# A change to a kernel

A Trainium2 kernel in raw Bass. Each change is traced through the code before it is run; then its result is given, and at the end why.

## The inputs

From the reference program:

~~~python
D_MODEL = 1024
BATCH = 1
SEQ = 512
DEPTH = 1
GRID_W = 64
HEAD_DIM = 64
ATTN_HEADS = 8
ATTN_KV_HEADS = 2
ATTN_GROUP = ATTN_HEADS // ATTN_KV_HEADS
ROPE_THETA = 10000.0
Q_BLOCK = 128
HGRN_HEADS = 8
HGRN_KEY_DIM = 64
HGRN_VAL_DIM = 64
HGRN_CHUNK = 32
ATTN_WIDTH = ATTN_HEADS * HEAD_DIM
KV_WIDTH = ATTN_KV_HEADS * HEAD_DIM
HGRN_KW = HGRN_HEADS * HGRN_KEY_DIM
HGRN_VW = HGRN_HEADS * HGRN_VAL_DIM
D_FF = 2816
NORM_EPS = 1e-6
IN_SPLITS = (ATTN_WIDTH, KV_WIDTH, KV_WIDTH, HGRN_KW, HGRN_KW, HGRN_KW, HGRN_VW, HGRN_VW, D_MODEL, D_MODEL)
IN_WIDTH = 3 * KV_WIDTH + ATTN_WIDTH - KV_WIDTH + 3 * HGRN_KW + 2 * HGRN_VW + 2 * D_MODEL
kernel_name = "hybrid_gqa_axial_hgrn2_macaron"
_drawn_inputs = setup_inputs
def setup_inputs(seed: int = 0) -> dict:
    key = jax.random.key(seed)
    ks = jax.random.split(key, 20)
    f32 = jnp.float32
    def w(k, shape, fan_in):
        return jax.random.normal(k, shape, f32) * (fan_in ** -0.5)
    def gain(k, shape):
        return 1.0 + 0.02 * jax.random.normal(k, shape, f32)
    return {
        "x": jax.random.normal(ks[0], (BATCH, SEQ, D_MODEL), f32),
        "ffn1_norm_g": gain(ks[1], (DEPTH, D_MODEL)),
        "ffn1_w_gate": w(ks[2], (DEPTH, D_MODEL, D_FF), D_MODEL),
        "ffn1_w_up": w(ks[3], (DEPTH, D_MODEL, D_FF), D_MODEL),
        "ffn1_w_down": w(ks[4], (DEPTH, D_FF, D_MODEL), D_FF),
        "mix_norm_g": gain(ks[5], (DEPTH, D_MODEL)),
        "w_in": w(ks[6], (DEPTH, D_MODEL, IN_WIDTH), D_MODEL),
        "q_norm_g": gain(ks[7], (DEPTH, HEAD_DIM)),
        "k_norm_g": gain(ks[8], (DEPTH, HEAD_DIM)),
        "hgrn_lb_logits": 0.1 * jax.random.normal(ks[9], (2, DEPTH + 1, HGRN_KW), f32),
        "hgrn_out_norm_g": gain(ks[10], (DEPTH, HGRN_VW)),
        "w_branch_attn": w(ks[11], (DEPTH, ATTN_WIDTH, D_MODEL), ATTN_WIDTH),
        "w_branch_hgrn": w(ks[12], (DEPTH, HGRN_VW, D_MODEL), HGRN_VW),
        "w_out": w(ks[13], (DEPTH, D_MODEL, D_MODEL), D_MODEL),
        "ffn2_norm_g": gain(ks[14], (DEPTH, D_MODEL)),
        "ffn2_w_gate": w(ks[15], (DEPTH, D_MODEL, D_FF), D_MODEL),
        "ffn2_w_up": w(ks[16], (DEPTH, D_MODEL, D_FF), D_MODEL),
        "ffn2_w_down": w(ks[17], (DEPTH, D_FF, D_MODEL), D_FF),
        "final_norm_g": gain(ks[18], (D_MODEL,)),
    }
def setup_inputs(seed=0):
    import zlib
    import numpy as np
    out = dict(_drawn_inputs(seed))
    spreads = {}
    factors = {'ffn1_norm_g': 5.869,
     'mix_norm_g': 5.759,
     'q_norm_g': 8.0,
     'k_norm_g': 8.0,
     'hgrn_lb_logits': 8.0,
     'hgrn_out_norm_g': 8.0,
     'ffn2_norm_g': 7.548,
     'final_norm_g': 2.91}
    for name, (base, spread) in spreads.items():
        noise = np.random.default_rng([zlib.crc32(name.encode()), seed]).standard_normal(out[name].shape)
        drawn = base * np.exp(spread * noise) if base else spread * noise
        out[name] = __import__('jax').numpy.asarray(drawn.astype(out[name].dtype))
    for name, factor in factors.items():
        out[name] = (out[name] * factor).astype(out[name].dtype)
    return out
~~~

## The kernel

This version passes the check below. Parts that the changes do not touch are left out, as marked.

~~~python
from contextlib import ExitStack
import numpy as np
import concourse.bass as bass
from concourse import mybir
F32 = mybir.dt.float32
F32R = mybir.dt.float32r
I32 = mybir.dt.int32
U32 = mybir.dt.uint32
ALU = mybir.AluOpType
ACT = mybir.ActivationFunctionType
AX = mybir.AxisListType
P = 128
D, S, FF = 1024, 512, 2816
HD = 64
NH, NKV = 8, 2
HH = 8
CHUNK = 32
SUPER = 2 * CHUNK
NSUP = S // SUPER
EPS = 1e-6
ROOT_D = D ** -0.5
KT = D // P
FT = FF // P
ST = S // P
UW = KT * P
DW = FT // 2 * P
RAW_SLOTS, W_SLOTS, AHEAD = 2, 4, 3
PAIRS = HH // 2
# ... lines 29 to 46 left out
TILES = 2 * PAIRS
SCRATCH = 2048
ITEMS = 4 * ST
MIX_CONSTS = [("cos", S), ("sin", S), ("keep", S), ("mask", 2 * P), ("head_mean", P)]
MIX_COLS = sum(w for _, w in MIX_CONSTS)
def build(nc, xT_in, up1, down1, proj, gates, branch, wout, up2, down2, mix_const, small_const, gains, gain_row, lb_logits, x_spill, out):
    with ExitStack() as ctx:
        def sb(name, shape, dt=F32):
            return ctx.enter_context(nc.sbuf_tensor(name, shape, dt))
        def sem(name):
            return ctx.enter_context(nc.semaphore(name))
        small = sb("small", [P, 2 * P])
        ones, ident = small[:, 0:P], small[:, P:2 * P]
        gain = sb("gain", [P, 40])
        fac = sb("fac", [P, 2, NSUP, 2])
        gq8 = sb("gq8", [P, 1])
        lbl = sb("lbl", [P, 2, HH])
        lb, one_minus_lb, lb_minus_one = (sb(n, [P, HH]) for n in ("lb", "one_minus_lb", "lb_minus_one"))
# ... lines 65 to 78 left out
        sq = sb("sq", [P, S])
# ... lines 80 to 84 left out
        def at(name, kib, shape, dt=F32):
            n = 4 * int(np.prod(shape[1:]))
            assert kib * 1024 + n <= REGION, name
            return nc.alloc_sbuf_tensor_at(name, shape, dt, offset=region_at + int(kib * 1024))
# ... lines 89 to 94 left out
        forget = at("forget", 0, [P, HH, S])
        yb = at("yb", 0, [P, 2 * PAIRS, S], F32R)
        ya_hi, ya_lo = at("ya_hi", 16, [P, 4, S], F32R), at("ya_lo", 24, [P, 4, S], F32R)
        hq, hgate = at("hq", 32, [P, 4, S]), at("hgate", 40, [P, 4, S])
        v_h = at("v_h", 48, [P, ST, S])
        consts = at("consts", 56, [P, MIX_COLS])
# ... lines 101 to 105 left out
        qk = at("qk", 64, [P, 5, S])
        v_a = at("v_a", 74, [P, ST, P])
        prob = at("prob", 76, [P, 2, S])
        prob_t = at("prob_t", 80, [P, 2, ST, P])
        q_cos = prob
        q_swap = [at("q_swap0", 16, [P, S]), at("q_swap1", 18, [P, S])]
        v_tmp = at("v_tmp", 85, [P, S])
        q_sq, q_ms, q_rs, q_t = (at(n, 87 + 2 * i, [P, S]) for i, n in enumerate(("q_sq", "q_ms", "q_rs", "q_t")))
        silu_tmp = [q_sq, q_ms, q_rs, q_t]
        k_in = [at("k_in0", 64, [P, S]), sq_sum]
        b_cum = [at("b_cum0", 66, [P, S]), at("b_cum1", 68, [P, S])]
        q_pad = [at("q_pad0", 78, [P, 7, S])[:, 0:7:6, :], xT[:, 6:8, :]]
# ... lines 118 to 124 stand in the diff
        decay = [at("decay0", 104, [P, S])[:], at("decay1", 106, [P, S])[:]]
        spare = at("spare", 108, [P, 1, S])
        o_ms, o_rs = at("o_ms", 92, [P, S]), at("o_rs", 94, [P, S])
        o_t = at("o_t", 56, [P, S])
        o_u = at("o_u", 58, [P, S])
        m_hi, m_lo = at("m_hi", 66, [P, KT, S], F32R), at("m_lo", 48, [P, KT, S], F32R)
        places = {"x": xT, "hq": hq, "hgate": hgate, "spare": spare, "k_in0": k_in[0][:].unsqueeze(1),
                  "k_in1": k_in[1][:].unsqueeze(1)}
        gate_at = [places[name][:, n, :] for name, n in GATE_PLACES]
        ps = ctx.enter_context(nc.psum_tensor("ps", [P, 8, S], F32))
        UP_BANKS, RES_BANKS, MEAN_BANK, Y_BANKS = (0, 2), 4, 6, (6, 7)
        XT_BANKS, TOK_BANKS = (4, 5, 7), (4, 0)
# ... lines 137 to 148 left out
        vt_done, vn_done = sem("vt_done"), sem("vn_done")
# ... lines 150 to 153 left out
        s_done, nm_done, p_done, pt_done = sem("s_done"), sem("nm_done"), sem("p_done"), sem("pt_done")
        pta_done, ptb_done, pv_done = sem("pta_done"), sem("ptb_done"), sem("pv_done")
        inv_done, pn_done, yahi_done, yalo_done = sem("inv_done"), sem("pn_done"), sem("yahi_done"), sem("yalo_done")
        fs_done, sl_done, sil_done = sem("fs_done"), sem("sl_done"), sem("sil_done")
        k_done, lf_done, b_done = sem("k_done"), sem("lf_done"), sem("b_done")
        d1_done, d3_done = sem("d1_done"), sem("d3_done")
        fd_done, fac_done, kfar_done, qfar_done = sem("fd_done"), sem("fac_done"), sem("kfar_done"), sem("qfar_done")
        e5_done = sem("e5_done")
# ... lines 162 to 170 stand in the diff
        br_read, m_done, mhi_done, mlo_done = sem("br_read"), sem("m_done"), sem("mhi_done"), sem("mlo_done")
        xt_done, xtok_done, grow_loaded = sem("xt_done"), sem("xtok_done"), sem("grow_loaded")
        tok_done, res_done, tsq_done, tgain_done = sem("tok_done"), sem("res_done"), sem("tsq_done"), sem("tgain_done")
        tv_done, tln_done, ty_done, trs_done = sem("tv_done"), sem("tln_done"), sem("ty_done"), sem("trs_done")
# ... lines 175 to 181 stand in the diff
        block = ctx.enter_context(nc.Block())
        last = UNITS - 1
        @block.sync
        def _(sp):
            def x_part(n):
                sp.dma_start(xT[:, n, :], xT_in[:, n, :]).then_inc(x_loaded[n], 16)
            def weight_part(i, h):
                part = slice(PART * h, PART * (h + 1))
                done = raw_loaded[i] if h == PARTS - 1 else part_loaded[h][i]
                sp.dma_start(raw[:, i, part], up1[i, :, part]).then_inc(done, 16)
            sp.dma_start(gain[:], gains).then_inc(const_loaded, 16)
# ... lines 193 to 196 left out
            for h in (2, 3):
                for i in range(FIRST_UNITS):
# ... lines 199 to 203 left out
            for i in range(FIRST_UNITS):
                sp.wait_ge(first_lo, FIRST_UNITS * (PARTS - 1) + i + 1)
                sp.dma_start(raw[:, i, 0:UW], up1[2 + i, :, :]).then_inc(raw_loaded[i], 16)
# ... lines 207 to 231 left out
            sp.wait_ge(out_stored, 16 * 2 * ST)
        @block.gpsimd
        def _(pool):
            nc.gpsimd.memset(g_lo[:, 0, :].bitcast(F32), 0.0).then_inc(warm_ready, 1)
            def accumulate(first, a):
                pool.wait_ge(sq_done, a + 1)
                if first:
                    nc.gpsimd.tensor_copy(sq_sum[:], sq[:]).then_inc(sum_done, 1)
                else:
                    pool.wait_ge(sum_done, a)
                    nc.gpsimd.tensor_tensor(sq_sum[:], sq_sum[:], sq[:], ALU.add).then_inc(sum_done, 1)
# ... lines 243 to 245 left out
            for d in range(2):
                nc.gpsimd.memset(decay[d], 0.0).then_inc(zero_done, 1)
            for masked in sc_m:
                nc.gpsimd.memset(masked[:], 0.0).then_inc(zero_done, 1)
            pool.wait_ge(mix_loaded, 16)
            for m in range(5):
                pool.wait_ge(qn_done, m + 1)
                if m >= 2:
# ... lines 254 to 274 stand in the diff
            def query(u):
                pool.wait_ge(e1_done, u + 1)
                pool.wait_ge(sil_done, u // 2 + 1)
                nc.gpsimd.tensor_tensor(q_sc[:], q_sc[:], hq[:, u // 2, :], ALU.mult).then_inc(qs_done, 1)
                pool.wait_ge(qs_done, u + 1)
                pool.wait_ge(fac_done, u + 1)
                late = 1 - u % 2
                nc.gpsimd.tensor_tensor(kq_far[:, :, late, :], supers(q_sc[:])[:, :, CHUNK * late:CHUNK * (late + 1)],
# ... lines 283 to 323 stand in the diff
            pool.wait_ge(grow_loaded, 16)
            for t in range(ST):
                pool.wait_ge(tsq_done, t + 1)
                nc.gpsimd.tensor_tensor(x_tok[:, t, 0:S], x_tok[:, t, 0:S], out_gain[:, 0:S], ALU.mult).then_inc(tgain_done, 1)
        @block.scalar
        def _(act):
            A = nc.scalar.activation
            for i in range(FIRST_UNITS):
                act.dma_start(raw[:, i, 0:PART], up1[i, :, 0:PART]).then_inc(part_loaded[0][i], 16)
            nc.scalar.preload_act_table_set("natural_log_exp_and_others")
            act.dma_start(xT[:, 1, :], xT_in[:, 1, :]).then_inc(x_loaded[1], 16)
            act.dma_start(raw[:, 0, PART:2 * PART], up1[0, :, PART:2 * PART]).then_inc(part_loaded[1][0], 16)
            act.dma_start(xT[:, 3, :], xT_in[:, 3, :]).then_inc(x_loaded[3], 16)
            act.sem_inc(unit_done, W_CREDIT)
            act.sem_inc(hi_done, FIRST_UNITS)
            def split_hi(cst, it=0, width=None):
# ... lines 340 to 345 left out
                A(w_hi[:, cst % 4, 0:width], raw[:, cst % 2, 0:width], ACT.Copy).then_inc(hi_done, 1)
            def x_tile(r, it, q, split):
# ... lines 348 to 351 left out
                A(sq[:], xT[:, n, :], ACT.Square).then_inc(sq_done, 1)
                if split:
                    A(h_hi[:, n, :], xT[:, n, :], ACT.Copy,
                      scale=gain[:, bass.ds(8 * r + n, 1)]).then_inc(hh_done, 1)
            def x_to_tokens(groups):
                for g in groups:
                    act.wait_ge(xt_done, g + 1)
                    A(x_tok[:, g // 2, S * (g % 2):S * (g % 2 + 1)], ps[:, XT_BANKS[g % 3], :], ACT.Copy).then_inc(xtok_done, 1)
            def down_tokens():
# ... lines 361 to 364 left out
                for t in range(ST):
                    act.wait_ge(res_done, t + 1)
                    A(xT[:, 2 + t, :], x_tok[:, t, 0:S], ACT.Square, scale=ROOT_D, accum_out=tok_sum[:, t, 0:1]).then_inc(tsq_done, 1)
                    for u in range(FT // 2 + 3 * t, min(FT, FT // 2 + 3 * t + 3)):
                        split_hi(base + u + AHEAD)
                for t in range(ST):
                    act.wait_ge(res_done, ST + t + 1)
# ... lines 372 to 375 left out
                    act.wait_ge(tsq_done, ST + t + 1)
                    A(tok_y[:, t:t + 1], tok_sum[:, t, 1:2], ACT.Ln, bias=tok_b[:, t:t + 1]).then_inc(tln_done, 1)
                    act.wait_ge(tln_done, t + 1)
                    A(tok_y[:, t:t + 1], tok_y[:, t:t + 1], ACT.Exp, scale=-0.5).then_inc(ty_done, 1)
                    act.wait_ge(trs_done, t + 1)
                    act.wait_ge(tgain_done, t + 1)
                    A(x_tok[:, t, 0:S], x_tok[:, t, 0:S], ACT.Copy, scale=tok_y[:, t:t + 1]).then_inc(out_act, 1)
                act.wait_ge(out_act, ST)
                act.dma_start(out[ST - 1, :, 0:S], x_tok[:, ST - 1, 0:S]).then_inc(out_stored, 16)
# ... lines 385 to 463 left out
            def normalize_probs(q):
                act.wait_ge(inv_done, q + 1)
                for a in range(2):
                    A(prob[:, a, :], prob[:, a, :], ACT.Copy, scale=inv_sum[:, q, a:a + 1]).then_inc(pn_done, 1)
            def y_hi(t):
                act.wait_ge(pv_done, 4 * t + 4)
                A(ya_hi[:, t, :], ps[:, Y_BANKS[t % 2], :], ACT.Copy).then_inc(yahi_done, 1)
            def sigmoids():
                act.wait_ge(proj_read, len(PROJ) + BANK_CREDIT)
                for j in range(HH):
                    A(forget[:, j, :], forget[:, j, :], ACT.Sigmoid).then_inc(fs_done, 1)
                    if j >= 4:
                        act.wait_ge(sil_done, j - 3)
                    A(silu_tmp[j % 4][:], (hq, hgate)[j // 4][:, j % 4, :], ACT.Sigmoid).then_inc(sl_done, 1)
# ... lines 478 to 483 left out
            for i, (kind, t) in enumerate(PROJ):
# ... lines 485 to 487 left out
                if 3 <= i <= 7:
# ... lines 489 to 492 left out
                    A(q_ms[:], ps[:, 4, :], ACT.Copy, bias=EPS).then_inc(qeps_done, 1)
# ... lines 494 to 496 left out
                    A(q_rs[:], q_rs[:], ACT.Exp, scale=-0.5).then_inc(qr_done, 1)
# ... lines 498 to 503 left out
                if kind in ("ak", "aq"):
# ... lines 505 to 508 left out
                    A(q_sq[:], qk[:, m, :], ACT.Square).then_inc(qsq_done, 1)
                w = V_TILES.get(i - 1)
                if w is not None:
                    act.wait_ge(vt_done, w + 1)
                    vt = ps[:, 7, :].rearrange("p (a b) -> p a b", b=P)
                    A(v_a[:] if w == 0 else v_h[:, :, P * (w - 1):P * w], vt, ACT.Copy).then_inc(vn_done, 1)
                q = i - FIRST_ITEM
                if q >= 6 and q % 4 == 2:
                    y_hi(q // 4 - 1)
                if q >= 1:
                    prob_t_copy(q - 1)
                if 0 <= q < ITEMS:
# ... lines 521 to 527 stand in the diff
                if u == 0:
                    act.wait_ge(pv_done, ITEMS)
                    act.wait_ge(zero_done, 4)
                if u:
                    act.wait_ge(sc_done, u)
                b, first, end = b_cum[u % 2], (1, 0)[u % 2], (SUPER - 1, 0)[u % 2]
                A(q_sc[:], k_sc[u % 2][:], ACT.Exp).then_inc(e1_done, 1)
                if u >= 2:
                    act.wait_ge(state_done, u - 1)
                act.wait_ge(fd_done, u + 1)
                A(fac[:, u % 2, :, :], fac[:, u % 2, :, :], ACT.Exp).then_inc(fac_done, 1)
                n = slice(first, first + NSUP - 1)
                ends = b[:].rearrange("p (n c) -> p n c", c=SUPER)[:, n, end]
                A(decay[u % 2].rearrange("p (e n) -> p e n", n=NSUP)[:, :, n],
                  ends.unsqueeze(1).to_broadcast([P, HD, NSUP - 1]), ACT.Exp).then_inc(e5_done, 1)
                act.wait_ge(e1_done, u + 1)
                A(k_sc[u % 2][:], k_sc[u % 2][:], ACT.Exp, scale=-1.0).then_inc(e2_done, 1)
# ... lines 545 to 548 left out
            def norm_exp(t):
                act.wait_ge(oms_done, t + 1)
                A(o_ms[:], ps[:, 6, :], ACT.Copy, bias=EPS).then_inc(oeps_done, 1)
                act.wait_ge(oeps_done, t + 1)
# ... lines 553 to 558 stand in the diff
            def keys_to_sbuf(u):
                act.wait_ge(kt_done, u + 1)
                if u:
                    act.wait_ge(con_done, u)
                A(k_nat[:], ps[:, 6, :], ACT.Copy).then_inc(kn_done, 1)
            def outputs_to_sbuf(t):
                act.wait_ge(o_done, 2 * t + 2)
                if t:
                    act.wait_ge(on_done, t)
                for a, rows in enumerate(head_rows):
                    out = o_t[rows, :].rearrange("p (j b c) -> p j b c", b=2, c=P)
                    for b, from_rows in enumerate(head_rows):
                        A(out[:, :, b, :], ps[from_rows, 7, 2 * P * a:2 * P * (a + 1)].rearrange("p (j c) -> p j c", c=P),
                          ACT.Copy).then_inc(ocp_done, 1)
                act.wait_ge(ocp_done, 4 * t + 4)
                A(o_ms[:], o_t[:], ACT.Square).then_inc(osq_done, 1)
# ... lines 575 to 586 left out
            for u in range(TILES):
                for g in GATES_TILE[u][:1]:
                    split_hi(gate_base + g + AHEAD)
                if u + 2 < TILES:
                    log_f(u + 2)
                if u and u % 2 == 0:
                    norm_exp(u // 2 - 1)
                if u + 1 < TILES:
# ... lines 595 to 606 stand in the diff
            split_hi(gate_base + GATES_LAST[1] + AHEAD)
            base = BASE["branch"]
            for n in range(KT):
                split_hi(base + n + AHEAD)
# ... lines 611 to 615 left out
                A(m_hi[:, n, :], gate_at[2 * n], ACT.Copy).then_inc(mhi_done, 1)
# ... lines 617 to 621 left out
            def wout_body(it):
                for q in range(4):
                    n = 4 * it + q
                    split_hi(base + q + AHEAD, it, UW)
# ... lines 626 to 631 left out
        def _(dve):
            V = nc.vector
            seq = [0]
            def link(ins):
                seq[0] += 1
                ins.then_inc(dve_seq, 1)
                dve.wait_ge(dve_seq, seq[0])
            def tt(out, a, b, op):
                return V.tensor_tensor(out, a, b, op)
            def stt(out, a, s, b, op0, op1):
                return V.scalar_tensor_tensor(out, a, s, b, op0, op1)
            def split_lo(cst, it=0, width=None):
# ... lines 644 to 648 left out
                tt(w_lo[:, cst % 4, 0:width], raw[:, cst % 2, 0:width], w_hi[:, cst % 4, 0:width].bitcast(F32),
                   ALU.subtract).then_inc(lo_done, 1)
            def newton(y, v, tmp):
                link(tt(tmp, y, y, ALU.mult))
                link(stt(tmp, tmp, -0.5, v, ALU.mult, ALU.mult))
                return stt(y, tmp, 1.5, y, ALU.add, ALU.mult)
            def rms_factor(m):
# ... lines 656 to 658 left out
                stt(rs[:], rs_t[:], 1.5, rs[:], ALU.add, ALU.mult).then_inc(rs_done, 1)
                dve.wait_ge(rs_done, m + 1)
            def h_tile(r, it, q):
                n = 2 * it + q
                dve.wait_ge(hh_done, 8 * r + n + 1)
                stt(h_lo[:, n, :], xT[:, n, :], gain[:, bass.ds(8 * r + n, 1)], h_hi[:, n, :].bitcast(F32),
                    ALU.mult, ALU.subtract).then_inc(h_done, 1)
# ... lines 666 to 742 left out
            dve.sem_inc(lo_done, RAW_CREDIT + FIRST_UNITS)
            for s in (gate_read, up_read, x_done, proj_read, br_read):
                dve.sem_inc(s, BANK_CREDIT)
            def first_parts(h):
                part = slice(PART * h, PART * (h + 1))
                for i in range(FIRST_UNITS):
                    dve.wait_ge(first_hi, FIRST_UNITS * h + i + 1)
                    tt(w_lo[:, i, part], raw[:, i, part], w_hi[:, i, part].bitcast(F32), ALU.subtract).then_inc(first_lo, 1)
            def first_sum(n):
                dve.wait_ge(sq_done, n + 1)
                dve.wait_ge(sum_done, n)
                tt(sq_sum[:], sq_sum[:], (sq, un)[n % 2][:], ALU.add).then_inc(sum_done, 1)
# ... lines 755 to 766 left out
            def y_lo(t):
                dve.wait_ge(yahi_done, t + 1)
                tt(ya_lo[:, t, :], ps[:, Y_BANKS[t % 2], :], ya_hi[:, t, :].bitcast(F32), ALU.subtract).then_inc(yalo_done, 1)
# ... lines 770 to 772 left out
            def attention_step(q):
                if 0 <= q - 1 < ITEMS:
                    dve.wait_ge(pt_done, 2 * q)
                    V.tensor_copy(prob_t[:, 1, :, :].rearrange("p a b -> p (a b)"), ps[:, 5, :]).then_inc(ptb_done, 1)
                if 0 <= q < ITEMS:
                    for a in range(2):
                        dve.wait_ge(s_done, 2 * q + 1 + a)
                        V.reduce_max(neg_max[:, q, a:a + 1], ps[:, 2 + a, :], AX.X, negate=True).then_inc(nm_done, 1)
            def lower_bound():
                dve.wait_ge(lb_loaded, 16)
                link(tt(lb[:], lbl[:, 0, :], lbl[:, 1, :], ALU.max))
                tt(lbt[:, 0, :], lbl[:, 0, :], lb[:], ALU.subtract)
                tt(lbt[:, 1, :], lbl[:, 1, :], lb[:], ALU.subtract).then_inc(lb_ready, 1)
                V.tensor_scalar(gq8[:], gain[:, 32:33], HD ** -0.5, None, ALU.mult)
                dve.wait_ge(lb_exp, 1)
                link(tt(lb[:], lbt[:, 0, :], lbt[:, 1, :], ALU.add))
                link(V.reciprocal(lb[:], lb[:]))
                link(tt(lb[:], lb[:], lbt[:, 0, :], ALU.mult))
                link(V.tensor_scalar(one_minus_lb[:], lb[:], -1.0, 1.0, ALU.mult, ALU.add))
# ... lines 792 to 799 stand in the diff
                    lower_bound()
                if 3 <= i <= 7:
                    m = i - 3
                    dve.wait_ge(qr_done, m + 1)
                    link(newton(q_rs[:], q_ms[:], q_t[:]))
                    stt(qk[:, m, :], qk[:, m, :], gain[:, 33:34] if m == 0 else gq8[:], q_rs[:],
                        ALU.mult, ALU.mult).then_inc(qn_done, 1)
                    dve.wait_ge(qn_done, m + 1)
                if 0 <= i - FIRST_ITEM - 1 < ITEMS:
# ... lines 809 to 819 left out
                dst = {"av": v_tmp[:], "hi": v_tmp[:], "ak": qk[:, 0, :], "aq": qk[:, min(1 + t, 4), :], "hf": forget[:, t, :],
                       "hq": hq[:, t % 4, :], "hg": hgate[:, t % 4, :]}[kind]
                dve.wait_ge(unit_done, base + i + 1 + W_CREDIT)
                tt(dst, ps[:, i % 2, :], rs[:], ALU.mult).then_inc(proj_read, 1)
                if 4 <= i <= 8:
# ... lines 825 to 827 left out
                    link(tt(q_t[:], q_swap[m % 2][:], c["sin"], ALU.mult))
                    dve.wait_ge(cos_done, m + 1)
                    tt(qk[:, m, :], q_cos[:, m % 2, :], q_t[:], ALU.add).then_inc(rope_done, 1)
# ... lines 831 to 835 left out
            def gate_evac(g):
# ... lines 837 to 839 left out
                tt(gate_at[g], ps[:, g % 2, :], rs[:], ALU.mult).then_inc(proj_read, 1)
            chunks = lambda t: t.rearrange("p (n c) -> p n c", c=CHUNK)
            supers = lambda t: t.rearrange("p (n c) -> p n c", c=SUPER)
            def cumulate(u):
                b, turn = b_cum[u % 2], slice(None, None, -1 if u % 2 else 1)
                dve.wait_ge(lf_done, u + 1)
                V.tensor_tensor_scan(b[:, turn], c["keep"], forget[:, u, turn], 0.0, ALU.mult, ALU.add).then_inc(b_done, 1)
                dve.wait_ge(b_done, u + 1)
# ... lines 848 to 863 stand in the diff
                tt(yb[:, 2 * t + 1, :], o_u[:], yb[:, 2 * t, :].bitcast(F32), ALU.subtract).then_inc(yblo_done, 1)
                dve.wait_ge(yblo_done, t + 1)
# ... lines 866 to 871 stand in the diff
                tt(kq_far[:, :, par, :], supers(k_sc[par][:])[:, :, CHUNK * par:CHUNK * (par + 1)],
                   fac[:, par, :, par].unsqueeze(2).to_broadcast([P, NSUP, CHUNK]), ALU.mult).then_inc(kfar_done, 1)
            def query_from_edge(u):
                dve.wait_ge(e4_done, u + 1)
# ... lines 876 to 879 left out
                for a, rows in enumerate(head_rows):
                    tt(q_pad[u % 2][rows, a, :], b_cum[u % 2][rows, :], hq[rows, u // 2, :], ALU.mult).then_inc(qe_done, 1)
            def mask_scores(u):
# ... lines 883 to 886 left out
                V.copy_predicated(sc_m[d][:].rearrange("p a (j b) -> p (a j) b", b=P),
                                  c["mask"][:, P * d:P * (d + 1)].bitcast(U32).unsqueeze(1).to_broadcast([P, 2 * ST, P]),
                                  ps[:, 2:4, :].rearrange("p a (j b) -> p (a j) b", b=P)).then_inc(scm_done, 1)
            def scan_states(u):
                dve.wait_ge(con_done, u + 1)
# ... lines 892 to 896 left out
                V.tensor_tensor_scan(flat[:, turn], decay[u % 2][:, turn], con[:, turn], 0.0, ALU.mult, ALU.add).then_inc(state_done, 1)
            g0, g1 = GATES_ATTN
            dve.wait_ge(s_done, 2 * ITEMS)
# ... lines 900 to 917 left out
            dve.wait_ge(zero_done, 4)
# ... lines 919 to 967 left out
        def _(pe):
            T = nc.tensor
            def product(bank, slot, tiles, moving_hi, moving_lo, first_wait=None, start=True, stop=True, off=0):
                for j in range(tiles):
# ... lines 972 to 976 left out
                    ins = T.matmul(ps[:, bank, :], w_lo[:, slot, cols], moving_hi(j), start=False,
# ... lines 978 to 988 left out
            def x_transposes(g):
# ... lines 990 to 992 left out
                for i in range(4):
                    ins = T.transpose(ps[:, XT_BANKS[g % 3], P * i:P * (i + 1)], xT[:, 4 * half + i, P * t:P * (t + 1)], ident)
                ins.then_inc(xt_done, 1)
            def token_products(t, half, slot, kp, last=False):
                rows = slice(P * t, P * (t + 1))
                for i in range(2):
# ... lines 999 to 1003 left out
                    ins = T.matmul(ps[:, bank, :], g_hi[:, j, rows], w_lo[:, slot, cols], start=False, stop=end)
                return ins
            def down_tokens():
                base, half_units = BASE["down2"], FT // 2
                pe.wait_ge(xtok_done, 2 * ST)
                for half in range(2):
# ... lines 1010 to 1012 left out
                    for kp in range(half_units - (2 if half else 0)):
# ... lines 1014 to 1017 left out
                        for t in range(ST):
                            ins = token_products(t, half, cst % 4, kp)
# ... lines 1020 to 1025 left out
            def first_pair():
                banks = UP_BANKS
                for j in range(KT):
# ... lines 1029 to 1038 left out
                    for i, bank in enumerate(banks):
                        if new:
                            pe.wait_ge(first_lo, FIRST_UNITS * h + i + 1)
                        ins = T.matmul(ps[:, bank, :], w_lo[:, i, cols], h_hi[:, j, :], start=False, stop=j == KT - 1)
# ... lines 1043 to 1087 left out
            def scores(q):
# ... lines 1089 to 1091 left out
                for a in range(2):
                    if q:
                        pe.wait_ge(p_done, 2 * q - 1 + a)
                    rows = slice(HD * a, HD * (a + 1))
                    T.matmul(ps[:, 2 + a, :], qk[rows, 1 + t, P * qt:P * (qt + 1)], qk[rows, 0, :],
                             start=True, stop=True).then_inc(s_done, 1)
            def prob_transposes(q):
                for a, ev in ((0, pta_done), (1, ptb_done)):
# ... lines 1100 to 1102 left out
                    for j in range(ST):
                        ins = T.transpose(ps[:, 4 + a, P * j:P * (j + 1)], prob[:, a, P * j:P * (j + 1)], ident)
                    ins.then_inc(pt_done, 1)
            def weighted(q):
# ... lines 1107 to 1109 left out
                if q == 4:
                    pe.wait_ge(vn_done, 5)
# ... lines 1112 to 1115 left out
                for j in range(ST):
                    for a in range(2):
                        rows = slice(HD * a, HD * (a + 1))
                        ins = T.matmul(ps[rows, Y_BANKS[t % 2], P * qt:P * (qt + 1)], v_a[:, j, rows], prob_t[:, a, j, :],
                                       start=j == 0, stop=j == ST - 1)
                ins.then_inc(pv_done, 1)
# ... lines 1122 to 1128 left out
            for i, (kind, t) in enumerate(PROJ):
# ... lines 1130 to 1138 left out
                if w is not None:
                    pe.wait_ge(proj_read, i + BANK_CREDIT)
                    if w:
                        pe.wait_ge(vn_done, w)
                    for j in range(ST):
                        ins = T.transpose(ps[:, 7, P * j:P * (j + 1)], v_tmp[:, P * j:P * (j + 1)], ident)
                    ins.then_inc(vt_done, 1)
                if 2 <= i <= 6:
# ... lines 1147 to 1150 left out
                    T.matmul(ps[:, 4, :], c["head_mean"], q_sq[:], start=True, stop=True).then_inc(qms_done, 1)
# ... lines 1152 to 1166 left out
            for q, g in zip(range(len(PROJ) - FIRST_ITEM, ITEMS + 3), GATES_ATTN):
                gate_unit(g)
                items(q)
            for g in GATES_SILU:
                gate_unit(g)
            def mean_square(t):
                pe.wait_ge(osq_done, t + 1)
                pe.wait_ge(kn_done, min(2 * t + 3, TILES))
                T.matmul(ps[:, 6, :], c["head_mean"], o_ms[:], start=True, stop=True).then_inc(oms_done, 1)
            def key_transposes(u):
                pe.wait_ge(ke_done, u + 1)
                if u >= 3 and u % 2:
                    pe.wait_ge(oeps_done, u // 2)
                if u:
                    pe.wait_ge(kn_done, u)
                for j in range(ST):
                    ins = T.transpose(ps[:, 6, P * j:P * (j + 1)], k_end[:, P * j:P * (j + 1)], ident)
                ins.then_inc(kt_done, 1)
            def chunk_scores(u):
                pe.wait_ge(qs_done, u + 1)
                pe.wait_ge(ks_done, u + 1)
                if u:
                    pe.wait_ge(scm_done, u)
                for j in range(ST):
                    cols = slice(P * j, P * (j + 1))
                    for a, rows in enumerate(head_rows):
                        T.matmul(ps[:, 2 + a, cols], k_sc[u % 2][rows, cols], q_sc[rows, cols], start=True, stop=True)
                pe.wait_ge(kfar_done, u + 1)
                pe.wait_ge(qfar_done, u + 1)
                early, late = u % 2, 1 - u % 2
                for n in range(NSUP):
                    s0 = SUPER * (n % 2) + CHUNK * early
                    cols = slice(SUPER * n + CHUNK * late, SUPER * n + CHUNK * (late + 1))
                    for a, rows in enumerate(head_rows):
                        ins = T.matmul(ps[s0:s0 + CHUNK, 2 + a, cols], kq_far[rows, n, early, :], kq_far[rows, n, late, :],
                                       start=True, stop=True)
# ... lines 1203 to 1216 stand in the diff
                pe.wait_ge(scm_done, u + 1)
                pe.wait_ge(qe_done, 2 * u + 2)
                pe.wait_ge(state_done, u + 1)
                if d == 0 and t:
                    pe.wait_ge(ocp_done, 4 * t)
                for j0 in (0, 2):
                    for a in range(2):
                        h = 2 * t + a
                        for b, rows in enumerate(head_rows):
                            T.matmul(ps[rows, 7, 2 * P * a + HD * j0:2 * P * a + HD * j0 + P], v_h[:, j0 + b, HD * h:HD * (h + 1)],
                                     sc_m[d][:, a, P * (j0 + b):P * (j0 + b + 1)], start=d == 0 and j0 == 0 and a == 0, stop=False)
                    for i in range(2):
                        for b, rows in enumerate(head_rows):
                            n = 2 * (j0 + b) + i
                            if n == (NSUP - 1 if d else 0):
                                continue
                            out = ps[rows, 7, :].rearrange("p (a j c) -> p a j c", a=2, c=SUPER)[:, :, j0 + i, :]
                            ins = T.matmul(out, state[d][:, :, n + 1 if d else n - 1], q_pad[d][:, :, SUPER * n:SUPER * (n + 1)],
                                           start=False, stop=d == 1 and n >= NSUP - 3)
                ins.then_inc(o_done, 1)
# ... lines 1237 to 1276 left out
def kernel(**inputs):
# ... lines 1278 to 1295 left out
    at, start = {}, 0
    for name, width in (("aq", NH * HD), ("ak", P), ("av", P), ("hq", S), ("ff", S), ("fb", S), ("hi", S), ("hg", S),
                        ("ga", D), ("gb", D)):
        at[name] = start
# ... lines 1300 to 1330 left out
    same = p[:, None] // SUPER == p[None] // SUPER
# ... lines 1332 to 1348 left out
~~~

## The check

Each version is built for the chip and then run in the instruction-level simulator with its race detector on. The run must end, and the outputs must be finite and agree with the reference within bounds. A version can fail by a data race, a semaphore race, a deadlock, NaN or inf, wrong values, a read of memory that it has not written, or a refusal by the build. The simulator fills memory that was never written with NaN and refuses most reads of bytes that still belong to an earlier tile.

## Change 1, to the kernel above

~~~diff
--- before.py
+++ after.py
@@ -118,7 +118,6 @@
         k_sc = [at("k_sc0", 70, [P, S]), at("k_sc1", 72, [P, S])]
         q_sc, k_end = at("q_sc", 74, [P, S]), at("k_end", 76, [P, S])
         k_nat = sq
-        v_exp = [at("v_exp0", 88, [P, ST, HD, 2]), at("v_exp1", 80, [P, ST, HD, 2])]
         kq_far = at("kq_far", 82, [P, NSUP, 2, CHUNK])
         state = [at("state0", 84, [P, HD, NSUP]), at("state1", 86, [P, HD, NSUP])]
         sc_m = [at("sc_m0", 96, [P, 2, S]), at("sc_m1", 100, [P, 2, S])]
@@ -162,9 +161,10 @@
         e1_done, e2_done, e3_done, e4_done = sem("e1_done"), sem("e2_done"), sem("e3_done"), sem("e4_done")
         qs_done, ks_done, ke_done, qe_done = sem("qs_done"), sem("ks_done"), sem("ke_done"), sem("qe_done")
         sc_done, scm_done, kt_done, kn_done = sem("sc_done"), sem("scm_done"), sem("kt_done"), sem("kn_done")
-        zero_done, vexp_done, con_done, state_done = sem("zero_done"), sem("vexp_done"), sem("con_done"), sem("state_done")
+        zero_done, con_done, state_done = sem("zero_done"), sem("con_done"), sem("state_done")
         o_done, osq_done, oms_done = sem("o_done"), sem("osq_done"), sem("oms_done")
         ocp_done, pad_zeroed = sem("ocp_done"), sem("pad_zeroed")
+        oy_done, og_done = sem("oy_done"), sem("og_done")
         oeps_done, or_done, on_done, ybhi_done, yblo_done = (sem(n) for n in (
             "oeps_done", "or_done", "on_done", "ybhi_done", "yblo_done"))
         spilled, x_back, sgate_done = sem("spilled"), sem("x_back"), sem("sgate_done")
@@ -175,7 +175,7 @@
         out_dve, out_act, out_stored = sem("out_dve"), sem("out_act"), sem("out_stored")
         part_loaded = [[sem(f"part_loaded{i}{h}") for i in range(2)] for h in range(3)]
         first_hi, first_lo, warm_ready = sem("first_hi"), sem("first_lo"), sem("warm_ready")
-        FIRST_UNITS, PARTS, PART, WARM, WARM_BANK = 2, 4, UW // 4, 8, 7
+        FIRST_UNITS, PARTS, PART, WARM, WARM_BANK = 2, 4, UW // 4, 11, 7
         PART_BEHIND = [1, 3, 4]
         RAW_CREDIT, W_CREDIT, BANK_CREDIT = RAW_SLOTS, W_SLOTS, 2
         head_rows = (slice(0, HD), slice(HD, P))
@@ -254,21 +254,17 @@
                     pool.wait_ge(rope_done, m - 1)
                 nc.gpsimd.tensor_tensor(q_cos[:, m % 2, :], qk[:, m, :], c["cos"], ALU.mult).then_inc(cos_done, 1)
             supers = lambda t: t.rearrange("p (n c) -> p n c", c=SUPER)
-            def key(u):
-                pool.wait_ge(fs_done, u + 1)
-                if u == 0:
-                    pool.wait_ge(s_done, 2 * ITEMS)
-                if u >= 2:
-                    pool.wait_ge(ks_done, u - 1)
-                nc.gpsimd.tensor_scalar(k_in[u % 2][:], forget[:, u, :], lb_minus_one[:, u:u + 1], one_minus_lb[:, u:u + 1],
-                                        ALU.mult, ALU.add).then_inc(k_done, 1)
             def to_end(u):
                 pool.wait_ge(b_done, u + 1)
+                b3 = supers(b_cum[u % 2][:])
+                if u >= 2:
+                    pool.wait_ge(kfar_done, u - 1)
+                upper, lower = (b3[:, :, 16:33:16], b3[:, :, 32:49:16]) if u % 2 else (b3[:, :, 31:48:16], b3[:, :, 15:32:16])
+                nc.gpsimd.tensor_tensor(fac[:, u % 2, :, :], upper, lower, ALU.subtract).then_inc(fd_done, 1)
                 if u == 0:
                     pool.wait_ge(pt_done, 2 * ITEMS)
                 else:
                     pool.wait_ge(kt_done, u)
-                b3 = supers(b_cum[u % 2][:])
                 end = b3[:, :, 0 if u % 2 else SUPER - 1]
                 nc.gpsimd.tensor_tensor(supers(k_end[:]), end.unsqueeze(2).to_broadcast([P, NSUP, SUPER]), b3,
                                         ALU.subtract).then_inc(d3_done, 1)
@@ -283,41 +279,29 @@
                                         fac[:, u % 2, :, late].unsqueeze(2).to_broadcast([P, NSUP, CHUNK]), ALU.mult).then_inc(qfar_done, 1)
             def key_to_end(u):
                 pool.wait_ge(e3_done, u + 1)
+                pool.wait_ge(k_done, u + 1)
                 nc.gpsimd.tensor_tensor(k_end[:], k_end[:], k_in[u % 2][:], ALU.mult).then_inc(ke_done, 1)
-            def values(p):
-                if p:
-                    pool.wait_ge(con_done, 2 * p)
-                else:
-                    pool.wait_ge(vn_done, 5)
-                    pool.wait_ge(sil_done, HH)
-                    pool.wait_ge(pv_done, ITEMS)
-                shape = [P, ST, HD, 2]
-                for a in range(2):
-                    h = 2 * p + a
-                    nc.gpsimd.tensor_tensor(v_exp[a][:], v_h[:, :, HD * h:HD * (h + 1)].unsqueeze(3).to_broadcast(shape),
-                                            gain[:, 38:40].unsqueeze(1).unsqueeze(1).to_broadcast(shape),
-                                            ALU.mult).then_inc(vexp_done, 1)
+            def gate_outputs(t):
+                pool.wait_ge(osq_done, t + 1)
+                pool.wait_ge(sil_done, HH)
+                nc.gpsimd.tensor_tensor(o_t[:], o_t[:], hgate[:, t, :], ALU.mult).then_inc(og_done, 1)
             pool.wait_ge(spilled, 16)
             nc.gpsimd.memset(q_pad[1], 0.0).then_inc(pad_zeroed, 1)
-            key(0)
-            key(1)
             pool.wait_ge(sil_done, HH)
             pool.wait_ge(pt_done, 2 * ITEMS)
             nc.gpsimd.memset(q_pad[0], 0.0).then_inc(pad_zeroed, 1)
             to_end(0)
             query(0)
             key_to_end(0)
-            values(0)
             to_end(1)
             for u in range(TILES - 1):
                 query(u + 1)
                 key_to_end(u + 1)
-                if u + 2 < TILES:
-                    key(u + 2)
-                if u % 2:
-                    values(u // 2 + 1)
+                if u and u % 2 == 0:
+                    gate_outputs(u // 2 - 1)
                 if u + 2 < TILES:
                     to_end(u + 2)
+            gate_outputs(PAIRS - 1)
             pool.wait_ge(mean_done, 2)
             for n in range(KT):
                 accumulate(n == 0, 16 + n)
@@ -521,7 +505,14 @@
                     exp_scores(q)
             gate_base = BASE["gates"]
             def log_f(u):
-                act.wait_ge(k_done, u + 1)
+                if u >= 2:
+                    act.wait_ge(ks_done, u - 1)
+                    act.wait_ge(ke_done, u - 1)
+                else:
+                    act.wait_ge(s_done, 2 * ITEMS)
+                act.wait_ge(fs_done, u + 1)
+                A(k_in[u % 2][:], forget[:, u, :], ACT.Identity, bias=one_minus_lb[:, u:u + 1],
+                  scale=lb_minus_one[:, u:u + 1]).then_inc(k_done, 1)
                 A(forget[:, u, :], forget[:, u, :], ACT.Ln, bias=lb[:, u:u + 1], scale=one_minus_lb[:, u:u + 1]).then_inc(lf_done, 1)
             def exponentials(u):
                 act.wait_ge(d1_done, u + 1)
@@ -553,6 +544,8 @@
                 A(o_rs[:], o_ms[:], ACT.Ln).then_inc(act_seq, 1)
                 act.wait_ge(act_seq, 5 + t + 1)
                 A(o_rs[:], o_rs[:], ACT.Exp, scale=-0.5).then_inc(or_done, 1)
+                act.wait_ge(or_done, t + 1)
+                A(o_u[:], o_rs[:], ACT.Square).then_inc(oy_done, 1)
             def yb_hi(t):
                 act.wait_ge(on_done, t + 1)
                 A(yb[:, 2 * t, :], o_u[:], ACT.Copy).then_inc(ybhi_done, 1)
@@ -595,12 +588,12 @@
                     keys_to_sbuf(u + 1)
                 for g in GATES_TILE[u][1:]:
                     split_hi(gate_base + g + AHEAD)
+                if u % 2:
+                    outputs_to_sbuf(u // 2)
                 if u + 2 < TILES:
                     exponentials(u + 2)
                 if u and u % 2 == 0:
                     yb_hi(u // 2 - 1)
-                if u % 2:
-                    outputs_to_sbuf(u // 2)
             split_hi(gate_base + GATES_LAST[0] + AHEAD)
             norm_exp(PAIRS - 1)
             yb_hi(PAIRS - 1)
@@ -792,8 +785,11 @@
                 link(V.tensor_scalar(lb_minus_one[:], lb[:], -1.0, None, ALU.add))
             def silu(j):
                 dve.wait_ge(sl_done, j + 1)
-                dst = (hq, hgate)[j // 4][:, j % 4, :]
-                tt(dst, dst, silu_tmp[j % 4][:], ALU.mult).then_inc(sil_done, 1)
+                if j < 4:
+                    tt(hq[:, j, :], hq[:, j, :], silu_tmp[j][:], ALU.mult).then_inc(sil_done, 1)
+                else:
+                    stt(hgate[:, j - 4, :], hgate[:, j - 4, :], gain[:, 30 + j:31 + j], silu_tmp[j - 4][:],
+                        ALU.mult, ALU.mult).then_inc(sil_done, 1)
             base = BASE["proj"]
             for i, (kind, t) in enumerate(PROJ):
                 if i == 2:
@@ -848,16 +844,12 @@
                 b3 = chunks(b[:])
                 mid = b3[:, :, CHUNK // 2 if u % 2 else CHUNK // 2 - 1]
                 tt(chunks(k_sc[u % 2][:]), b3, mid.unsqueeze(2).to_broadcast([P, 2 * NSUP, CHUNK]), ALU.subtract).then_inc(d1_done, 1)
-                b6 = supers(b[:])
-                if u % 2:
-                    tt(fac[:, 1, :, :], b6[:, :, 16:33:16], b6[:, :, 32:49:16], ALU.subtract).then_inc(fd_done, 1)
-                else:
-                    tt(fac[:, 0, :, :], b6[:, :, 31:48:16], b6[:, :, 15:32:16], ALU.subtract).then_inc(fd_done, 1)
             def normalize(t):
-                dve.wait_ge(or_done, t + 1)
-                link(newton(o_rs[:], o_ms[:], o_u[:]))
-                link(stt(o_t[:], o_t[:], gain[:, 34 + t:35 + t], o_rs[:], ALU.mult, ALU.mult))
-                tt(o_u[:], o_t[:], hgate[:, t, :], ALU.mult).then_inc(on_done, 1)
+                dve.wait_ge(oy_done, t + 1)
+                link(stt(o_u[:], o_u[:], -0.5, o_ms[:], ALU.mult, ALU.mult))
+                link(stt(o_rs[:], o_u[:], 1.5, o_rs[:], ALU.add, ALU.mult))
+                dve.wait_ge(og_done, t + 1)
+                tt(o_u[:], o_t[:], o_rs[:], ALU.mult).then_inc(on_done, 1)
                 dve.wait_ge(on_done, t + 1)
             def yb_lo(t):
                 dve.wait_ge(ybhi_done, t + 1)
@@ -866,6 +858,7 @@
             def query_key(u):
                 par = u % 2
                 dve.wait_ge(e2_done, u + 1)
+                dve.wait_ge(k_done, u + 1)
                 tt(k_sc[par][:], k_sc[par][:], k_in[par][:], ALU.mult).then_inc(ks_done, 1)
                 dve.wait_ge(ks_done, u + 1)
                 dve.wait_ge(fac_done, u + 1)
@@ -1203,14 +1196,17 @@
                 ins.then_inc(sc_done, 1)
             def contributions(u):
                 pe.wait_ge(kn_done, u + 1)
-                pe.wait_ge(vexp_done, u // 2 * 2 + 2)
+                if u == 0:
+                    pe.wait_ge(vn_done, 5)
                 if u >= 2:
                     pe.wait_ge(state_done, u - 1)
-                for j in range(ST):
+                for n in range(NSUP):
+                    j, tokens = n // 2, head_rows[n % 2]
                     for a, rows in enumerate(head_rows):
-                        ins = T.matmul(ps[rows, 4 + u % 2, :].rearrange("p (e n) -> p e n", n=NSUP)[:, :, 2 * j:2 * j + 2],
-                                       k_nat[:, P * j + HD * a:P * j + HD * (a + 1)],
-                                       v_exp[a][:, j, :, :], start=True, stop=True)
+                        h = u // 2 * 2 + a
+                        ins = T.matmul(ps[rows, 4 + u % 2, :].rearrange("p (e n) -> p e n", n=NSUP)[:, :, n],
+                                       k_nat[tokens, P * j + HD * a:P * j + HD * (a + 1)],
+                                       v_h[tokens, j, HD * h:HD * (h + 1)], start=True, stop=True)
                 ins.then_inc(con_done, 1)
             def outputs(u):
                 t, d = u // 2, u % 2
~~~

### Trace

1. The hunks in order.
 - `v_exp` (88 and 80 KiB) goes; `vexp_done` goes; `oy_done` and `og_done` arrive; `WARM` goes from 8 to 11.
 - Pool: `key` is removed; `to_end` also writes `fac` and increments `fd_done`; `key_to_end` waits on `k_done`; `values` is replaced by `gate_outputs`, which writes `o_t`.
 - Scalar: `log_f` writes `k_in`; `norm_exp` writes `o_u`; `outputs_to_sbuf` moves ahead of `exponentials`.
 - Vector: `silu` folds in gain columns; `cumulate` loses `fac`; `normalize` is rewritten; `query_key` waits on `k_done`.
 - Tensor: `contributions` multiplies 64-row slices of `k_nat` and `v_h` into banks 4 and 5.

2. `v_exp` and `vexp_done`. The users were `values` and `contributions`, and both are rewritten, so no printed use remains. With `values` went waits on `con_done`, `vn_done` 5, `sil_done` and `pv_done`. `vn_done` 5 reappears in `contributions(0)`. `pv_done` remains in `exponentials(0)`, ahead of `e1_done`, hence ahead of `k_sc`, `kq_far` and `k_end` being finished. `WARM` only lengthens a count whose loop is not printed.

3. `fac` on Pool. For u=0 and 1 the slots are fresh. For u=2, `pool.wait_ge(kfar_done, u - 1)` asks for 1, which is `query_key(0)` having read `fac[:, 0]`. The other reader, `query(0)`, is an earlier Pool instruction, covered by Pool's own wait on `qs_done` 2 in `query(1)`, which comes before `to_end(2)`. Could `b_cum` be changed in place before Pool reads it? `exponentials(u)` waits on `fd_done` u+1, and the unprinted `e4_done` write sits with the later exponentials; `d3_done` comes after the `fac` subtract in Pool order. The slices agree with the removed ones: odd 16:33:16 minus 32:49:16, even 31:48:16 minus 15:32:16.

4. `k_in` on Scalar. `Identity` with scale `lb_minus_one` and bias `one_minus_lb` equals the old mult and add. For u=0 the old content of `k_in0` is `qk`, whose score reads end at `s_done` 2*ITEMS, which is waited on. For u=2, `ks_done` 1 and `ke_done` 1 cover both readers of slot 0, `query_key(0)` and `key_to_end(0)`. For u=7, both ask for 6, covering u=5. Is `lb_minus_one` written in time? `lower_bound` links it before later `proj_read` increments, and `sigmoids` waits for all of those. The Ln that overwrites `forget` is issued after the read on the same engine, with no wait between the two. New readers wait on `k_done` u+1.

5. A cycle through `log_f`? At Scalar trip u, `log_f(u + 2)` needs `ke_done` u+1. `key_to_end(u)` needs `e3_done` u+1, from `exponentials(u)`, issued two trips earlier. There is no cycle on the printed lines.

6. `outputs_to_sbuf` ahead of `exponentials`. In trip 1 Scalar waits for `o_done` 2, thus `outputs(1)`, which wants `scm_done` 2, `qe_done` 4 and `state_done` 2. All of them belong to tile 1, whose exponentials come before trip 0. Whether the Tensor or Vector loop puts tile 3 work ahead of that is in lines left out, so this is not counted.
 Pool trip 2 runs `gate_outputs(0)`, needing `osq_done` 1, supplied by Scalar trip 1; then `to_end(4)`, which Scalar needs for `exponentials(4)` in trip 2. Its `kt_done` 4 needs `key_transposes(3)`, which needs `oeps_done` 1, given by `norm_exp(0)` early in trip 2. That chain closes. The last, `gate_outputs(3)`, needs `osq_done` 4 from trip 7.

7. Normalization. `norm_exp` puts y squared in `o_u` after `or_done`; Vector forms -0.5·y²·v, adds 1.5 and multiplies by y, the same Newton step. `oy_done` t+1 gates it. Pool's `o_t` multiply waits on `osq_done`, so the Square has read `o_t`; Vector waits on `og_done`. `outputs_to_sbuf(t)` waits on `on_done` t before rewriting `o_t`. Gain columns: `30 + j` for j=4..7 gives 34..37, the old `34 + t`.
 Can Scalar overwrite `o_u` while `yb_lo(t-1)` still reads it? `on_done` alone does not cover that reader. The printed `dve.wait_ge(yblo_done, t + 1)` holds Vector at the end of `yb_lo`; if the mask for tile 2t+1 is issued after it, `scm_done` to `o_done` to `osq_done` to `oms_done` orders the write. The Vector loop is left out, so this stays open and carries little weight.

8. `contributions`, values first. For u=0, n=0: j=0, tokens 0:64; n=1: j=0, tokens 64:128; n=7: j=3, tokens 64:128. Each product is K=64, M=64, N=64, written to columns e*8+n. All 512 columns of both partition halves get written over n=0..7. Superchunk n is exactly 64 tokens, so the sums equal those the masked `v_exp` gave. `start=True` clears bits only, and nothing accumulates here, so the values survive.

9. Same block, as array placement. The Trainium skill's TensorE page says the row tile comes from the operands' start partition and the column tile from the output's. Now the issue order for u=0, bank 4:
 - n=0, a=0: row tile 0, output partitions 0:64.
 - n=0, a=1: row tile 0, output partitions 64:128.
 - n=1, a=0: row tile 64, output partitions 0:64.
 - n=1, a=1: row tile 64, output partitions 64:128.
 The first and third write quadrants 0 and 1 of bank 4 from different row tiles. The second and fourth do so in quadrants 2 and 3. Is there a wait between them? The only waits, `kn_done`, `vn_done` and `state_done`, stand before the loop, and the only increment is on the last product.

10. Does queue order settle it? The PSUM page says different row tiles may not access one bank at the same time, that software must synchronize them, and that two such TensorE writes into one bank × quadrant raise the collision. The TensorE page adds that matmuls on distinct row groups run concurrently, starting about 4 ns apart. In-order start and finish therefore does not separate these writes. Disjoint columns do not help, because the collision is per bank × quadrant.

11. Is the pairing avoided elsewhere in print? `chunk_scores` reads `k_sc[u % 2][rows, cols]` into bank `2 + a`, so each row tile has its own bank; `kq_far` and `scores` do likewise. `outputs` and `weighted` contract over all 128 partitions, the former through a zero-padded `q_pad`. The removed `v_exp`, with its two-column mask, also kept the contraction at 128 rows. The changed loop is the one printed place where two row tiles alternate on a single bank, in all 8 tiles, 7 alternations each.

12. Weighing. The scalar, Pool and Vector moves close on printed waits, apart from the Ln over `forget`, the `o_u` overwrite and the loop orders that lie in unprinted lines. The row-tile conflict in banks 4 and 5 is present on every schedule from u=0, before any `o_u` reuse. The forecast is a PSUM bank conflict, reported as a race, met first in `contributions(0)` between n=0 and n=1. The doubt is whether the detector models two Tensor writes this way; if it does not, the version should pass.

Verdict before the run: it fails with a data race (chance of passing: 32 in 100).

### Result

The version failed with a data race.

~~~text
PsumBankConflict: PSUM bank conflict (core 0): PE WRITE(ps) and the earlier PE WRITE(ps) both use PSUM bank 4, partitions 0-31, and nothing orders them: the earlier instruction is PE instruction #2683 and engine PE is only synchronized with PE instructions through #2658. PSUM collision: two Tensor Engine matmuls from different row tiles (stationary operands at SBUF partitions 0 and 64, tiling mode 64x64) write the same PSUM bank quadrant (partitions 0-63 and 0-63) without ordering. The PE array runs different row tiles of one tiling mode concurrently; on trn2 this is NRT error 1004 (PSUM_COLLISION) at 4 or more fp32 columns per matmul and silently wrong sums at 1-2 columns.
Prior Instruction I-5266 :  PE Matmult wait:S[vn_done]>=5 out=[dt.float32@ps_set+2048:[[4096, 64], [8, 64]]] in=[dt.float32@v_h_62_set:[[2048, 64], [1, 64]], dt.float32@sq_set:[[512, 64], [1, 64]]] start_tensor_calc=True stop_tensor_calc=True tile_size=(64, 64) tile_position=(0, 0) 
Current Instruction I-5268 :  PE Matmult out=[dt.float32@ps_set+2049:[[4096, 64], [8, 64]]] in=[dt.float32@v_h_62_set+131072:[[2048, 64], [1, 64]], dt.float32@sq_set+32768:[[512, 64], [1, 64]]] start_tensor_calc=True stop_tensor_calc=True tile_size=(64, 64) tile_position=(64, 0) 
~~~

## Trying a fix

Steps 9 and 10 found this fault. I-5266 is n=0, a=0 of `contributions(0)`, position (0, 0); I-5268 is n=1, a=0, position (64, 0). Both write bank 4. A completion wait between all even and all odd superchunks supplies the missing order, keeping the bank layout.

~~~diff
--- before.py
+++ after.py
@@ -165,5 +165,5 @@
         o_done, osq_done, oms_done = sem("o_done"), sem("osq_done"), sem("oms_done")
         ocp_done, pad_zeroed = sem("ocp_done"), sem("pad_zeroed")
-        oy_done, og_done = sem("oy_done"), sem("og_done")
+        oy_done, og_done, con_even_done = sem("oy_done"), sem("og_done"), sem("con_even_done")
         oeps_done, or_done, on_done, ybhi_done, yblo_done = (sem(n) for n in (
             "oeps_done", "or_done", "on_done", "ybhi_done", "yblo_done"))
@@ -1201,11 +1201,16 @@
                 if u >= 2:
                     pe.wait_ge(state_done, u - 1)
-                for n in range(NSUP):
-                    j, tokens = n // 2, head_rows[n % 2]
-                    for a, rows in enumerate(head_rows):
-                        h = u // 2 * 2 + a
-                        ins = T.matmul(ps[rows, 4 + u % 2, :].rearrange("p (e n) -> p e n", n=NSUP)[:, :, n],
-                                       k_nat[tokens, P * j + HD * a:P * j + HD * (a + 1)],
-                                       v_h[tokens, j, HD * h:HD * (h + 1)], start=True, stop=True)
+                for half, tokens in enumerate(head_rows):
+                    if half:
+                        pe.wait_ge(con_even_done, u + 1)
+                    for j in range(ST):
+                        n = 2 * j + half
+                        for a, rows in enumerate(head_rows):
+                            h = u // 2 * 2 + a
+                            ins = T.matmul(ps[rows, 4 + u % 2, :].rearrange("p (e n) -> p e n", n=NSUP)[:, :, n],
+                                           k_nat[tokens, P * j + HD * a:P * j + HD * (a + 1)],
+                                           v_h[tokens, j, HD * h:HD * (h + 1)], start=True, stop=True)
+                    if half == 0:
+                        ins.then_inc(con_even_done, 1)
                 ins.then_inc(con_done, 1)
             def outputs(u):
~~~

Row tile 0 finishes its eight products before row tile 64 starts. The next use of the same bank waits on `state_done`, which follows `con_done`. The wait needs only an earlier Tensor completion, so it adds no cycle. One more semaphore is a small risk. The larger one is the `o_u` overwrite of step 7, whose Vector order is left out; it likely holds. A pass is expected. Chance of passing: 77 in 100.

The patched version passed the check.

The pass confirms that one Tensor wait between the even and the odd superchunks orders the two row tiles, and that `o_u` and the extra semaphore raised no fault in the simulator; the patched version was not run on a chip. The patch cures the fault. It keeps every part of the change and gives up the overlap of the two row tiles within a tile. No single hunk was tested alone.

## Why change 1 failed

The rule that decides the case is on the Trainium skill's PSUM page: two row tiles of one tiling mode may not write one bank quadrant unordered, even at disjoint columns. Before the change, `v_exp` kept every product of `contributions` at 128 rows, so no row tiles alternated. A chip would be harmed: the page puts error 1004 at 4 or more fp32 columns, and each product here has 64.

The trace in hindsight. The forecast of a failure was right, and steps 9 and 10 decided it. The result settles step 12's doubt whether the detector models two Tensor writes. Step 7's `o_u` question stays open on the printed lines, because the Vector loop is left out; the patched version keeps those lines, and its simulator pass showed no fault there. Step 6 rested partly on left-out lines: the place of the first exponentials before the loop is not printed.

To carry over. When a change narrows a matmul's contraction to part of the 128 partitions, list the row tile, column tile and bank of successive products, and check that no two row tiles of one tiling mode write one bank quadrant with nothing to order them but the Tensor queue.
